# A change to a kernel

A Trainium2 kernel in Tile. Each change is traced through the code before it is run; then its result is given, and at the end why.

## The inputs

From the reference program:

~~~python
D_MODEL = 1024
BATCH = 1
SEQ = 2048
DEPTH = 1
HEAD_DIM = 64
N_HEADS = 8
N_KV_HEADS = 2
GROUP = N_HEADS // N_KV_HEADS
WINDOW = 128
BLOCK = 128
ATTN_SCALE = HEAD_DIM ** -0.5
ATTN_WIDTH = N_HEADS * HEAD_DIM
KV_WIDTH = N_KV_HEADS * HEAD_DIM
CONV_GROUPS = 8
CONV_WIDTH = CONV_GROUPS * 64
CONV_K = 3
IN_WIDTH = ATTN_WIDTH + 2 * KV_WIDTH + 3 * CONV_WIDTH + 2 * D_MODEL
D_FF = 2816
FFN_CONV_K = 3
NORM_EPS = 1e-5
kernel_name = "hybrid_swa_sink_shortconv_gated_convffn"
_drawn_inputs = setup_inputs
def setup_inputs(seed: int = 0) -> dict:
    key = jax.random.key(seed)
    ks = jax.random.split(key, 16)
    f32 = jnp.float32
    def nrm(k, shape, scale):
        return jax.random.normal(k, shape, f32) * scale
    return {
        "x": nrm(ks[0], (BATCH, SEQ, D_MODEL), 1.0),
        "mix_norm": 1.0 + nrm(ks[1], (DEPTH, D_MODEL), 0.02),
        "w_in": nrm(ks[2], (DEPTH, D_MODEL, IN_WIDTH), D_MODEL ** -0.5),
        "b_in": nrm(ks[3], (DEPTH, IN_WIDTH), 0.02),
        "sinks": nrm(ks[4], (DEPTH, N_HEADS), 0.5),
        "conv_w": nrm(ks[5], (DEPTH, CONV_K, CONV_WIDTH), CONV_K ** -0.5),
        "w_attn_branch": nrm(ks[6], (DEPTH, ATTN_WIDTH, D_MODEL), ATTN_WIDTH ** -0.5),
        "w_conv_branch": nrm(ks[7], (DEPTH, CONV_WIDTH, D_MODEL), CONV_WIDTH ** -0.5),
        "w_out": nrm(ks[8], (DEPTH, D_MODEL, D_MODEL), D_MODEL ** -0.5),
        "ffn_norm": 1.0 + nrm(ks[9], (DEPTH, D_MODEL), 0.02),
        "w_up": nrm(ks[10], (DEPTH, D_MODEL, 2 * D_FF), D_MODEL ** -0.5),
        "ffn_conv_w": nrm(ks[11], (DEPTH, FFN_CONV_K, 2 * D_FF), FFN_CONV_K ** -0.5),
        "w_down": nrm(ks[12], (DEPTH, D_FF, D_MODEL), D_FF ** -0.5),
        "final_norm": 1.0 + nrm(ks[13], (D_MODEL,), 0.02),
    }
def setup_inputs(seed=0):
    import zlib
    import numpy as np
    out = dict(_drawn_inputs(seed))
    spreads = {}
    factors = {'mix_norm': 2.742, 'sinks': 64.0, 'ffn_norm': 12.036, 'final_norm': 7.532, 'b_in': 3.412}
    for name, (base, spread) in spreads.items():
        noise = np.random.default_rng([zlib.crc32(name.encode()), seed]).standard_normal(out[name].shape)
        drawn = base * np.exp(spread * noise) if base else spread * noise
        out[name] = __import__('jax').numpy.asarray(drawn.astype(out[name].dtype))
    for name, factor in factors.items():
        out[name] = (out[name] * factor).astype(out[name].dtype)
    return out
~~~

## The kernel

This version passes the check below. Parts that the changes do not touch are left out, as marked.

~~~python
from contextlib import ExitStack
import concourse.bass as bass
import concourse.tile as tile
from concourse import mybir
from concourse._compat import with_exitstack
from concourse.masks import make_identity
F32 = mybir.dt.float32
F32R = mybir.dt.float32r
ALU = mybir.AluOpType
AF = mybir.ActivationFunctionType
AX = mybir.AxisListType
P = 128
S = 2048
D = 1024
T = 512
NCH = S // T
NT = T // P
KD = D // P
NH, HD, G = 8, 64, 4
DFF = 2816
NF = DFF // P
EPS = 1e-5
# ... lines 23 to 102 stand in the diff
    def tick():
        for e in list(later):
            e[0] -= 1
# ... lines 106 to 119 stand in the diff
        nc.tensor.matmul(ps, al, bh, start=False, stop=stop)
# ... lines 121 to 132 stand in the diff
            return ps
        t = tmp(f"r{name}")
        nc.vector.tensor_tensor(out=t, in0=ps, in1=rb, op=ALU.mult)
        return t
    def split(dh, dl, src):
        nc.scalar.copy(out=dh, in_=src)
        nc.vector.tensor_sub(out=dl, in0=src, in1=dh.bitcast(F32))
    def split_bias(dh, dl, src, b):
        nc.scalar.activation(out=dh, in_=src, func=AF.Identity, bias=b)
        nc.vector.scalar_tensor_tensor(out=dl, in0=src, scalar=b, in1=dh.bitcast(F32), op0=ALU.add, op1=ALU.subtract)
    def split_scale(dh, dl, src, g):
        nc.scalar.activation(out=dh, in_=src, func=AF.Copy, scale=g)
        nc.vector.scalar_tensor_tensor(out=dl, in0=src, scalar=g, in1=dh.bitcast(F32), op0=ALU.mult, op1=ALU.subtract)
    def square_sum(acc, src, k):
        if k == 0:
            nc.scalar.activation(out=acc, in_=src, func=AF.Square)
            return
# ... lines 150 to 157 stand in the diff
        parts = [acc, *more]
        for t in range(n):
            for i, a in enumerate(parts):
                nc.tensor.matmul(ps[:, t:t + 1], a[:, t * P:(t + 1) * P], ones, start=i == 0, stop=i == len(parts) - 1)
        ms = p_s.tile([P, NT], F32, name=f"ms{name}", tag="ms")
        r = p_s.tile([P, NT], F32, name=f"r{name}", tag="r")
        nc.vector.tensor_scalar(out=ms[:, :n], in0=ps[:, :n], scalar1=1.0 / D, scalar2=EPS, op0=ALU.mult, op1=ALU.add)
        nc.gpsimd.tensor_tensor(out=r[:, :n], in0=ms[:, :n], in1=nhalf[:, :n], op=ALU.pow)
        return r[:, :n]
    def rstd_row(r, name, copy=True):
        pb = psum(f"rb{name}")
        n = r.shape[-1]
        for t in range(n):
# ... lines 171 to 205 stand in the diff
        return st, xT
    def mixer_inputs(c, xT, st):
        if c:
            nc.scalar.copy(out=kT[:, :, 0:P], in_=kT[:, :, T:T + P].bitcast(F32))
            nc.scalar.copy(out=vt[:, 0, :, :], in_=vt[:, NT, :, :].bitcast(F32))
        q = p_16.tile([P, 2, 4, T], F32R, name=f"q{c}", tag="t16")
        vT = tmp(f"vT{c}")
        rb = None
        def take_k(ps):
            for kv in range(2):
                r = ROWS[kv]
                split_bias(kT[r, kv, P:], kT[r, 2 + kv, P:], ps[r, :], bc[r, I_K:I_K + 1])
                nc.scalar.copy(out=kT[ROWS[1 - kv], kv, P:], in_=kT[r, kv, P:].bitcast(F32))
        def take_v(ps):
            nc.scalar.activation(out=vT, in_=ps, func=AF.Identity, bias=bc[:, I_V:I_V + 1])
        def take_q(j, ps):
            for kv in range(2):
# ... lines 223 to 233 stand in the diff
            p0 = project(c, I_Q, xT, "q0_0")
            r = rstd_tokens(acc, "a0")
            p1 = project(c, I_Q + 1, xT, "q0_1")
            rb = rstd_row(r, "a0")
            take_k(scaled(pk, rb, "k0"))
            take_v(scaled(pv, rb, "v0"))
            take_q(0, scaled(p0, rb, "q0_0"))
            take_q(1, scaled(p1, rb, "q0_1"))
        else:
            take_k(project(c, I_K, xT, f"k{c}"))
            take_v(project(c, I_V, xT, f"v{c}"))
            for j in range(2):
                take_q(j, project(c, I_Q + j, xT, f"q{c}_{j}"))
        take_q(2, project(c, I_Q + 2, xT, f"q{c}_2", rb))
        pv = psum(f"vp{c}")
        for t in range(NT):
            nc.tensor.transpose(pv[:, t * P:(t + 1) * P], vT[:, t * P:(t + 1) * P], ident)
        split(vt[:, 1:, 0::3, :], vt[:, 1:, 1:3, :], pv.rearrange("p (t k d) -> p t k d", t=NT, k=2))
        take_q(3, project(c, I_Q + 3, xT, f"q{c}_3", rb))
        return q, rb
    def scores(c, q, b):
# ... lines 255 to 261 stand in the diff
            for kv in range(2):
                ps = psum(f"sc{c}_{b}_{hp}_{kv}").rearrange("p (h n) -> p h n", h=2)
                for h in range(2):
                    nc.tensor.matmul(ps[:, h, k0:], q[:, kv, hp * 2 + h, qs], kT[:, kv, keys], start=True, stop=False)
                    nc.tensor.matmul(ps[:, h, k0:], q[:, kv, hp * 2 + h, qs], kT[:, 2 + kv, keys], start=False, stop=True)
                nc.vector.scalar_tensor_tensor(out=ss[kv][:, hp * 2:hp * 2 + 2, k0:256], in0=ps[:, :, k0:],
                                               scalar=SCALE, in1=mask[:, None, k0:].to_broadcast([P, 2, 256 - k0]),
                                               op0=ALU.mult, op1=ALU.add)
        for kv in range(2):
            s = ss[kv]
            nm = f"{c}_{b}_{kv}"
            m = p_s.tile([P, G], F32, name=f"m{nm}", tag="m")
            den = p_s.tile([P, G], F32, name=f"den{nm}", tag="den")
            rden = p_s.tile([P, G], F32, name=f"rden{nm}", tag="rden")
            nc.vector.tensor_reduce(out=m, in_=s[:, :, k0:], axis=AX.X, op=ALU.max, negate=True)
            for g in range(G):
                nc.scalar.activation(out=s[:, g, k0:], in_=s[:, g, k0:], func=AF.Exp, bias=m[:, g:g + 1],
                                     accum_out=den[:, g:g + 1])
            nc.vector.reciprocal(out=rden, in_=den)
            nc.vector.tensor_tensor(out=s[:, :, k0:256], in0=s[:, :, k0:256],
                                    in1=rden[:, :, None].to_broadcast([P, G, 256 - k0]), op=ALU.mult)
        return ss
    def weights_to_keys(c, b, ss):
        pts = {}
        for kv in range(2):
            for kb in range(1 if c == 0 and b == 0 else 0, 2):
# ... lines 288 to 294 stand in the diff
    def attend(c, b, pts, attn):
        o = tmp(f"o{c}_{b}")
        for kv in range(2):
            po = psum(f"po{c}_{b}_{kv}")
            mms = [(vt[:, b + kb, 2 * kv:2 * kv + 2, :].rearrange("p a d -> p (a d)"), pt[:, i, :])
                   for (kv_, kb), pt in pts.items() if kv_ == kv for i in range(2)]
            for n, (v, p) in enumerate(mms):
                nc.tensor.matmul(po, v, p, start=n == 0, stop=n == len(mms) - 1)
            mine, other = ROWS[kv], ROWS[1 - kv]
            nc.scalar.copy(out=o[mine, :], in_=po[other, :])
            nc.vector.tensor_tensor(out=o[mine, :], in0=po[mine, :], in1=o[mine, :], op=ALU.add)
        bs = slice(b * P, (b + 1) * P)
        split(attn[:, 0, :, bs], attn[:, 1, :, bs], o.rearrange("p (g t) -> p g t", g=G))
    def conv_tiles(c, xT, rb, conv):
        for ct in range(4):
            ps = project(c, I_CC + ct, xT, f"cc{c}_{ct}", rb)
            cc = tmp(f"ccs{c}_{ct}")
            nc.scalar.activation(out=cc, in_=ps, func=AF.Identity, bias=bc[:, I_CC + ct:I_CC + ct + 1])
            yield
            ps = project(c, I_CX + ct, xT, f"cx{c}_{ct}", rb)
            u = tmp(f"u{c}_{ct}", T + 2)
            if c:
                nc.scalar.copy(out=u[:, 0:2], in_=uh[:, ct, :])
            else:
                nc.gpsimd.memset(u[:, 0:2], 0.0)
            nc.vector.scalar_tensor_tensor(out=u[:, 2:], in0=ps, scalar=bc[:, I_CX + ct:I_CX + ct + 1], in1=cc,
                                           op0=ALU.add, op1=ALU.mult)
# ... lines 322 to 329 left out
            nc.vector.scalar_tensor_tensor(out=y, in0=ps, scalar=bc[:, I_CB + ct:I_CB + ct + 1], in1=y, op0=ALU.add,
                                           op1=ALU.mult)
            split(conv[:, 0, ct, :], conv[:, 1, ct, :], y)
            yield
    def gate(c, i, xT, rb):
        ps = project(c, i, xT, f"g{c}_{i}", rb)
        t = tmp(f"sg{c}_{i}")
        nc.scalar.activation(out=t, in_=ps, func=AF.Sigmoid, bias=bc[:, i:i + 1])
        return t
    def mixer(c, xT, st):
        q, rb = mixer_inputs(c, xT, st)
        attn = p_16.tile([P, 2, 4, T], F32R, name=f"attn{c}", tag="t16")
        conv = p_16.tile([P, 2, 4, T], F32R, name=f"conv{c}", tag="t16")
        fill = conv_tiles(c, xT, rb, conv)
        next(fill)
        ss = scores(c, q, 0)
        for _ in range(3):
            next(fill)
        for b in range(1, NT):
            nxt = scores(c, q, b)
            pts = weights_to_keys(c, b - 1, ss)
            next(fill)
            attend(c, b - 1, pts, attn)
            for _ in range(2 if b < NT - 1 else 1):
                next(fill)
            ss = nxt
        sa = gate(c, I_GA, xT, rb)
# ... lines 357 to 365 stand in the diff
            nsa = gate(c, I_GA + j + 1, xT, rb) if j < 7 else None
            product(pa, wt, range(4), pairs(attn, 4))
# ... lines 368 to 516 stand in the diff
            w_down, final_norm):
    import numpy as np
    f = {k: np.asarray(v) for k, v in locals().items() if k != "np"}
    def heads(a):
        return a.reshape((2, G, HD) + a.shape[1:]).swapaxes(0, 1).reshape(a.shape)
    def cols(a):
        return a.reshape(KD, P, -1, P).transpose(2, 1, 0, 3).reshape(-1, P, 1024)
    def down(g):
        a = f["w_down"][0][GROUPS[g][0] * P:(GROUPS[g][-1] + 1) * P]
        n = FG[g]
        return a.reshape(n, P, n, 8 // n, P).transpose(2, 1, 3, 0, 4).reshape(n, P, 1024)
    w_in0 = f["w_in"][0]
    w_in0 = np.concatenate([heads(w_in0[:, :512].T).T, w_in0[:, 512:]], axis=1)
    b_in0 = np.concatenate([heads(f["b_in"][0][:512]), f["b_in"][0][512:]])
    branch = np.concatenate([heads(f["w_attn_branch"][0]), f["w_conv_branch"][0]], axis=0)
    w = np.concatenate([cols(w_in0), cols(branch), cols(f["w_out"][0]), cols(f["w_up"][0])]
                       + [down(g) for g in range(len(FG))])
    return {
        "x": f["x"][0].reshape(NCH, T, KD, P).transpose(0, 2, 3, 1),
        "w": w,
        "bcol": b_in0.reshape(34, P).T,
        "g1": f["mix_norm"][0].reshape(KD, P).T,
        "g2": f["ffn_norm"][0].reshape(KD, P).T,
        "gf": f["final_norm"].reshape(KD, P).T,
        "cw": f["conv_w"][0].reshape(3, 4, P).transpose(2, 1, 0).reshape(P, 12),
        "fcw": f["ffn_conv_w"][0].reshape(3, 2 * NF, P).transpose(2, 1, 0).reshape(P, 6 * NF),
        "sinks": f["sinks"].reshape(1, NH),
    }
def kernel(**inputs):
# ... lines 546 to 553 left out
    for name in _INS:
        a = _np.ascontiguousarray(laid[name])
        arrays[f"in_{name}_dram"] = a
        args.append(nc.dram_tensor(f"in_{name}_dram", a.shape, _mybir.dt.from_np(a.dtype), kind="ExternalInput").ap())
    for i, (shape, dtype) in enumerate(_OUTS):
        dt = _mybir.dt.from_np(_np.dtype(dtype))
        args.append(nc.dram_tensor(f"out_{i}_dram", shape, dt, kind="ExternalOutput").ap())
# ... lines 561 to 564 left out
~~~

## The check

Each version is built for the chip and then run in the instruction-level simulator with its race detector on. The run must end, and the outputs must be finite and agree with the reference within bounds. A version can fail by a data race, a semaphore race, a deadlock, NaN or inf, wrong values, a read of memory that it has not written, or a refusal by the build. The simulator fills memory that was never written with NaN and refuses most reads of bytes that still belong to an earlier tile. Tile gives a tile its slot at its first write; tiles of one tag take their slots in the order in which the code first writes them, while other ready work may be reordered; a deadlock over slots is found when the kernel is built.

## Change 1, to the kernel above

~~~diff
--- before.py
+++ after.py
@@ -23,80 +23,102 @@
 SCALE = HD ** -0.5
 NEG = -1e30
 ROWS = [slice(0, HD), slice(HD, 2 * HD)]
-FG = [2, 4, 4, 4, 4, 4]
+FG = [4, 4, 4, 4, 4, 2]
 W_IN, W_BR, W_OUT, W_UP, W_DN = 0, 34, 42, 50, 94
 I_Q, I_K, I_V, I_CB, I_CC, I_CX, I_GA, I_GC = 0, 4, 5, 6, 10, 14, 18, 26
 GROUPS = [list(range(sum(FG[:i]), sum(FG[:i + 1]))) for i in range(len(FG))]
 def _dn_tiles(g):
     n = FG[g]
     return [W_DN + GROUPS[g][0] + i for i in range(n)], 8 // n
-def _ffn_steps():
-    steps = [("up", 0, f) for f in GROUPS[0]]
-    for g in range(len(GROUPS)):
-        nxt = GROUPS[g + 1] if g + 1 < len(GROUPS) else []
-        if nxt:
-            steps.append(("up", g + 1, nxt[0]))
-        steps.append(("down", g, None))
-        steps += [("up", g + 1, f) for f in nxt[1:]]
-    return steps
-FFN_STEPS = _ffn_steps()
-def _chunk_order():
+def _mixer_order():
     o = [I_K, I_V] + [I_Q + j for j in range(4)]
     for ct in range(4):
         o += [I_CC + ct, I_CX + ct, I_CB + ct]
     for j in range(8):
         o += [I_GA + j, I_GC + j, W_BR + j]
-    o += [W_OUT + i for i in range(8)]
-    for kind, g, f in FFN_STEPS:
-        o += [W_UP + f, W_UP + NF + f] if kind == "up" else _dn_tiles(g)[0]
+    return o + [W_OUT + i for i in range(8)]
+def _ffn_order():
+    o = []
+    for f in range(NF):
+        o.append(("A", f))
+        if f:
+            o.append(("S4", f - 1))
+        o += [("S21", f), ("S3", f)]
+    o.append(("S4", NF - 1))
+    for g in range(len(GROUPS)):
+        o += _dn_tiles(g)[0]
     return o
 @with_exitstack
 def layer_kernel(ctx: ExitStack, tc: tile.TileContext, x, w, bcol, g1, g2, gf, cw, fcw, sinks, out):
     nc = tc.nc
     const = ctx.enter_context(tc.tile_pool(name="const", bufs=1))
-    p_x = ctx.enter_context(tc.tile_pool(name="xT", bufs=1))
-    p_16 = ctx.enter_context(tc.tile_pool(name="t16", bufs=4))
-    p_wr = ctx.enter_context(tc.tile_pool(name="wr", bufs=2))
+    p_16 = ctx.enter_context(tc.tile_pool(name="t16", bufs=6))
     p_wh = ctx.enter_context(tc.tile_pool(name="wh", bufs=4))
-    p_4 = ctx.enter_context(tc.tile_pool(name="b4", bufs=8))
-    p_t = ctx.enter_context(tc.tile_pool(name="tmp", bufs=7))
-    p_r = ctx.enter_context(tc.tile_pool(name="rows", bufs=1))
     p_s = ctx.enter_context(tc.tile_pool(name="small", bufs=4))
     p_ps = ctx.enter_context(tc.tile_pool(name="ps", bufs=8, space=bass.MemoryType.PSUM))
+    p_d = ctx.enter_context(tc.tile_pool(name="dram", bufs=1, space=bass.MemoryType.DRAM))
+    pool = {}
     def psum(name):
         return p_ps.tile([P, 512], F32, name=name, tag="ps")
     def tmp(name, n=512):
-        return p_t.tile([P, n], F32, name=name, tag="tmp")
-    def load_stage(c):
-        st = p_16.tile([P, KD, T], F32, name=f"xst{c}", tag="t16")
-        for k in range(KD):
-            nc.sync.dma_start(out=st[:, k, :], in_=x[c, k])
-        return st
+        what = "tmp" if "tmp" in pool else "e"
+        return pool[what].tile([P, n], F32, name=name, tag=what)
+    def dram(name, shape, dt=F32):
+        return p_d.tile(shape, dt, name=name, tag=name)
     def load_const(ap, shape, name):
         t = const.tile(shape, F32, name=name)
         nc.sync.dma_start(out=t, in_=ap)
         return t
-    kT = const.tile([P, 4, P + T], F32R, name="kT")
-    vt = const.tile([P, NT + 1, 4, HD], F32R, name="vt")
-    uh = const.tile([P, 4, 2], F32, name="uh")
-    fh = const.tile([P, 2 * NF, 2], F32, name="fh")
-    fe = const.tile([P, 2 * NF, 2], F32, name="fe")
-    nc.gpsimd.memset(uh, 0.0)
-    nc.gpsimd.memset(kT[:, 2:, :].bitcast(F32), 0.0)
-    order = [(c, i) for c in range(NCH) for i in _chunk_order()]
+    h_d = [[dram(f"hd{c}_{k}", [P, T]) for k in range(KD)] for c in range(NCH)]
+    hn_d = [[dram(f"hnd{c}_{k}", [P, T]) for k in range(KD)] for c in range(NCH)]
+    up_d = [[dram(f"upd{d}_{i}", [P, 2, 4, T]) for i in range(7)] for d in range(2)]
+    act_d = [[[dram(f"actd{d}_{n}_{g}", [P, 2, FG[g], T]) for g in range(len(FG))] for n in range(2)]
+             for d in range(2)]
+    order = [(c, i) for c in range(NCH) for i in _mixer_order()] + [(NCH + d, i) for d in range(2) for i in _ffn_order()]
     ready = {}
+    pairs_raw = {}
     state = {"next": 0, "use": 0}
-    LOOK = 2
+    def raw_tile(name):
+        return pool["wr"].tile([P, 1024], F32, name=name, tag="wr")
     def fetch(parts=1):
         n = state["next"]
         state["next"] = n + 1
-        raw = p_wr.tile([P, 1024], F32, name=f"wr{n}", tag="wr")
         ready[n] = t = p_wh.tile([P, 2, 1024], F32R, name=f"wh{n}", tag="wh")
-        for i in range(parts):
-            cut = slice(i * 1024 // parts, (i + 1) * 1024 // parts)
-            nc.sync.dma_start(out=raw[:, cut], in_=w[order[n][1], :, cut])
+        where, i = order[n]
+        if isinstance(i, tuple):
+            yield fetch_sums(t, where, *i)
+            return
+        raw = raw_tile(f"wr{n}")
+        for p in range(parts):
+            cut = slice(p * 1024 // parts, (p + 1) * 1024 // parts)
+            nc.sync.dma_start(out=raw[:, cut], in_=w[i, :, cut])
             split(t[:, 0, cut], t[:, 1, cut], raw[:, cut])
             yield
+    def fetch_sums(t, where, kind, f):
+        lo, hi = slice(0, 512), slice(512, 1024)
+        nm = f"{where}_{f}"
+        if kind == "A":
+            r1, r2 = raw_tile(f"wra{nm}"), raw_tile(f"wrb{nm}")
+            pairs_raw[where, f] = [r1, r2]
+            nc.sync.dma_start(out=r1, in_=w[W_UP + f])
+            nc.sync.dma_start(out=r2, in_=w[W_UP + NF + f])
+            split(t[:, 0, :], t[:, 1, :], r1)
+        elif kind == "S21":
+            r1, r2 = pairs_raw[where, f]
+            s = raw_tile(f"ws{nm}")
+            pairs_raw[where, f].append(s)
+            nc.vector.tensor_tensor(out=s[:, hi], in0=r2[:, lo], in1=r2[:, hi], op=ALU.add)
+            nc.vector.tensor_tensor(out=s[:, lo], in0=s[:, hi], in1=r1[:, lo], op=ALU.add)
+            split(t[:, 0, :], t[:, 1, :], s)
+        elif kind == "S3":
+            r1, r2, s = pairs_raw[where, f]
+            s3 = pool["e"].tile([P, 512], F32, name=f"ws3{nm}", tag="e")
+            nc.vector.tensor_tensor(out=s3, in0=r1[:, lo], in1=r2[:, lo], op=ALU.add)
+            split(t[:, 0, lo], t[:, 1, lo], s3)
+            nc.vector.tensor_tensor(out=r2[:, lo], in0=s[:, lo], in1=r1[:, hi], op=ALU.add)
+        else:
+            r2 = pairs_raw.pop((where, f))[1]
+            split(t[:, 0, :], t[:, 1, :], r2)
     later = []
     def after(n, step):
         later.append([n, step])
@@ -106,14 +128,19 @@
             if e[0] < 0:
                 later.remove(e)
                 e[1]()
-    def weights(c, i):
+    def weights(c, i, look=None):
         tick()
         n = state["use"]
         assert order[n] == (c, i), (order[n], c, i)
         state["use"] = n + 1
-        while state["next"] <= min(n + LOOK, len(order) - 1):
+        look = look or (2 if c < NCH else 3)
+        while state["next"] <= min(n + look, len(order) - 1):
+            if order[state["next"]][0] >= NCH and "e" not in pool:
+                break
             list(fetch())
-        return ready.pop(n).rearrange("p s (k n) -> p s k n", k=KD)
+        return ready.pop(n)
+    def wtile(c, i, look=None):
+        return weights(c, i, look).rearrange("p s (k n) -> p s k n", k=KD)
     def mm3(ps, ah, al, bh, bl, start, stop):
         nc.tensor.matmul(ps, ah, bh, start=start, stop=False)
         nc.tensor.matmul(ps, ah, bl, start=False, stop=False)
@@ -121,12 +148,12 @@
     def product(ps, wt, ws, srcs):
         for n, (wi, src) in enumerate(zip(ws, srcs)):
             mm3(ps, wt[:, 0, wi, :], wt[:, 1, wi, :], src[0], src[1], n == 0, n == len(srcs) - 1)
-    def pairs(t, n):
+    def pairs(t, n=4):
         return [(t[:, 0, k, :], t[:, 1, k, :]) for k in range(n)]
     def project(c, i, xT, name, rb=None):
-        wt = weights(c, i)
+        wt = wtile(c, i)
         ps = psum(name)
-        product(ps, wt, range(KD), pairs(xT, KD))
+        product(ps, wt, range(KD), [x for t in xT for x in pairs(t)])
         return scaled(ps, rb, name)
     def scaled(ps, rb, name):
         if rb is None:
@@ -150,8 +177,12 @@
         sq = tmp("sq")[:, :src.shape[-1]]
         nc.scalar.activation(out=sq, in_=src, func=AF.Square)
         nc.vector.tensor_tensor(out=acc, in0=acc, in1=sq, op=ALU.add)
+    def row_tile(name, tag, bufs=1):
+        if "rows" in pool:
+            return pool["rows"].tile([P, T], F32, name=name, tag=tag, bufs=bufs)
+        return pool["u"].tile([P, 2 * T + 2], F32, name=name, tag="u")[:, :T]
     def new_acc(name):
-        return p_r.tile([P, T], F32, name=name, tag="acc")
+        return row_tile(name, "acc")
     def rstd_tokens(acc, name, more=()):
         ps = psum(f"ss{name}")
         n = acc.shape[-1] // P
@@ -171,35 +202,42 @@
             nc.tensor.transpose(pb[:, t * P:(t + 1) * P], r[:, t:t + 1].to_broadcast([P, P]), ident)
         if not copy:
             return pb[:, :n * P]
-        rb = p_r.tile([P, T], F32, name=f"rbs{name}", tag="rb", bufs=2)
+        rb = row_tile(f"rbs{name}", "rb", 2)
         nc.scalar.copy(out=rb[:, :n * P], in_=pb[:, :n * P])
         return rb[:, :n * P]
     def rstd_later(acc, name, use, n=1):
         after(n, lambda: (lambda r: after(1, lambda: use(rstd_row(r, name))))(rstd_tokens(acc, name)))
-    def norm1_scale(c, st):
+    def norm1_sums(c):
         acc = new_acc(f"acca{c}")
         for k in range(KD):
-            square_sum(acc, st[:, k, :], k)
-        def scale(rb):
-            for k in range(KD):
-                nc.vector.scalar_tensor_tensor(out=st[:, k, :], in0=st[:, k, :], scalar=g1c[:, k:k + 1], in1=rb,
-                                               op0=ALU.mult, op1=ALU.mult)
-        rstd_later(acc, f"a{c}", scale)
-    def norm1_split(c, st):
-        xT = p_x.tile([P, 2, KD, T], F32R, name=f"xnT{c}", tag="xT")
+            t = tmp(f"xs{c}_{k}")
+            nc.sync.dma_start(out=t, in_=x[c, k])
+            square_sum(acc, t, k)
+            yield
+        rows = {}
+        rstd_later(acc, f"a{c}", lambda rb: rows.update(rb=rb))
+        yield rows
+    def norm1_split(c, rows):
+        xT = x_tiles(c)
         for k in range(KD):
-            split(xT[:, 0, k, :], xT[:, 1, k, :], st[:, k, :])
-        return xT
+            t = tmp(f"xn{c}_{k}")
+            nc.sync.dma_start(out=t, in_=x[c, k])
+            nc.vector.scalar_tensor_tensor(out=t, in0=t, scalar=g1c[:, k:k + 1], in1=rows["rb"], op0=ALU.mult,
+                                           op1=ALU.mult)
+            split(xT[k // 4][:, 0, k % 4, :], xT[k // 4][:, 1, k % 4, :], t)
+            yield xT
+    def x_tiles(c):
+        return [p_16.tile([P, 2, 4, T], F32R, name=f"xnT{c}_{i}", tag="t16") for i in range(2)]
     def first_loads():
         st = p_16.tile([P, KD, T], F32, name="xst0", tag="t16")
-        xT = p_x.tile([P, 2, KD, T], F32R, name="xnT0", tag="xT")
+        xT = x_tiles(0)
         fetches = [fetch(4), fetch(4)]
         for k in range(KD):
             if k % 2 == 0:
                 for f in fetches:
                     next(f)
             nc.sync.dma_start(out=st[:, k, :], in_=x[0, k])
-            split_scale(xT[:, 0, k, :], xT[:, 1, k, :], st[:, k, :], g1c[:, k:k + 1])
+            split_scale(xT[k // 4][:, 0, k % 4, :], xT[k // 4][:, 1, k % 4, :], st[:, k, :], g1c[:, k:k + 1])
         for f in fetches:
             list(f)
         list(fetch())
@@ -223,11 +261,11 @@
                 r = ROWS[kv]
                 split_bias(q[r, kv, j, :], q[ROWS[1 - kv], kv, j, :], ps[r, :], bc[r, I_Q + j:I_Q + j + 1])
         if c == 0:
-            wk, wv = weights(c, I_K), weights(c, I_V)
+            wk, wv = wtile(c, I_K), wtile(c, I_V)
             pk, pv = psum("k0"), psum("v0")
             for k in range(KD):
                 for wt, ps in ((wk, pk), (wv, pv)):
-                    mm3(ps, wt[:, 0, k, :], wt[:, 1, k, :], xT[:, 0, k, :], xT[:, 1, k, :], k == 0, k == KD - 1)
+                    mm3(ps, wt[:, 0, k, :], wt[:, 1, k, :], *pairs(xT[k // 4])[k % 4], k == 0, k == KD - 1)
             acc = new_acc("acca0")
             for k in range(KD):
                 square_sum(acc, st[:, k, :], k)
@@ -255,7 +293,7 @@
         k0 = P if c == 0 and b == 0 else 0
         keys = slice(b * P + k0, b * P + 256)
         qs = slice(b * P, (b + 1) * P)
-        ss = [p_4.tile([P, G, 257], F32, name=f"s{c}_{b}_{kv}", tag="b4") for kv in range(2)]
+        ss = [pool["b4"].tile([P, G, 257], F32, name=f"s{c}_{b}_{kv}", tag="b4") for kv in range(2)]
         for kv in range(2):
             nc.scalar.copy(out=ss[kv][:, :, 256], in_=sinkb[:, kv * G:(kv + 1) * G])
         for hp in range(2):
@@ -288,7 +326,7 @@
                 ps = psum(f"pt{c}_{b}_{kv}_{kb}")
                 for g in range(G):
                     nc.tensor.transpose(ps[:, g * P:(g + 1) * P], ss[kv][:, g, kb * P:(kb + 1) * P], ident)
-                pt = p_4.tile([P, 2, T], F32R, name=f"pts{c}_{b}_{kv}_{kb}", tag="b4")
+                pt = pool["b4"].tile([P, 2, T], F32R, name=f"pts{c}_{b}_{kv}_{kb}", tag="b4")
                 split(pt[:, 0, :], pt[:, 1, :], ps)
                 pts[kv, kb] = pt
         return pts
@@ -357,9 +395,11 @@
         pts = weights_to_keys(c, NT - 1, ss)
         sc = gate(c, I_GC, xT, rb)
         attend(c, NT - 1, pts, attn)
+        filler = fillers(c)
         merged = [p_16.tile([P, 2, 4, T], F32R, name=f"mg{c}_{i}", tag="t16") for i in range(2)]
         for j in range(8):
-            wt = weights(c, W_BR + j)
+            wt = wtile(c, W_BR + j)
+            next(filler, None)
             pc, pa = psum(f"brc{c}_{j}"), psum(f"bra{c}_{j}")
             product(pc, wt, range(4, 8), pairs(conv, 4))
             nc.vector.tensor_tensor(out=sc, in0=pc, in1=sc, op=ALU.mult)
@@ -368,149 +408,265 @@
             nc.vector.tensor_tensor(out=sa, in0=pa, in1=sa, op=ALU.mult)
             nc.vector.tensor_tensor(out=sa, in0=sa, in1=sc, op=ALU.add)
             split(merged[j // 4][:, 0, j % 4, :], merged[j // 4][:, 1, j % 4, :], sa)
+            next(filler, None)
             if j < 7:
                 sa, sc = nsa, gate(c, I_GC + j + 1, xT, rb)
         return merged
+    def fillers(c):
+        sums = norm1_sums(c + 1) if c + 1 < NCH else iter(())
+        ups = up_operands(0, (c - 2) * 2, (c - 1) * 2) if c >= 2 else iter(())
+        for i in range(16):
+            if i < 9:
+                rows = next(sums, None)
+                if rows is not None:
+                    next_rows[c + 1] = rows
+            next(ups, None)
+            yield
+        for _ in ups:
+            pass
     def load_h(c):
         hs = []
         for k in range(0, KD, 2):
-            t = p_4.tile([P, 2, T], F32, name=f"h{c}_{k}", tag="b4")
+            t = pool["b4"].tile([P, 2, T], F32, name=f"h{c}_{k}", tag="b4")
             for i in range(2):
                 nc.sync.dma_start(out=t[:, i, :], in_=x[c, k + i])
                 hs.append(t[:, i, :])
         return hs
     def out_proj(c, merged, hs):
-        hT = p_x.tile([P, 2, KD, T], F32R, name=f"hnT{c}", tag="xT")
         acc = new_acc(f"accb{c}")
+        fill = norm1_split(c + 1, next_rows.pop(c + 1)) if c + 1 < NCH else iter(())
+        xT = None
         for j in range(KD):
-            wt = weights(c, W_OUT + j)
+            wt = wtile(c, W_OUT + j)
             ps = psum(f"wo{c}_{j}")
-            product(ps, wt, range(KD), pairs(merged[0], 4) + pairs(merged[1], 4))
+            product(ps, wt, range(KD), pairs(merged[0]) + pairs(merged[1]))
             nc.vector.tensor_tensor(out=hs[j], in0=ps, in1=hs[j], op=ALU.add)
-            split_scale(hT[:, 0, j, :], hT[:, 1, j, :], hs[j], g2c[:, j:j + 1])
+            nc.sync.dma_start(out=h_d[c][j], in_=hs[j])
             square_sum(acc, hs[j], j)
-        return hT, acc
-    def ffn_edges():
-        w3 = fcwc.rearrange("p (f k) -> p f k", k=3)
-        t = p_s.tile([P, 2 * NF], F32, name="fet", tag="fet", bufs=1)
-        nc.vector.tensor_tensor(out=fe[:, :, 0], in0=fh[:, :, 1], in1=w3[:, :, 1], op=ALU.mult)
-        nc.vector.tensor_tensor(out=t, in0=fh[:, :, 0], in1=w3[:, :, 0], op=ALU.mult)
-        nc.vector.tensor_tensor(out=fe[:, :, 0], in0=fe[:, :, 0], in1=t, op=ALU.add)
-        nc.vector.tensor_tensor(out=fe[:, :, 1], in0=fh[:, :, 1], in1=w3[:, :, 0], op=ALU.mult)
-    def ffn_tap(c, ft, u):
-        w3 = [fcwc[:, ft * 3 + k:ft * 3 + k + 1] for k in range(3)]
-        a = tmp(f"a{c}_{ft}")
-        nc.scalar.activation(out=a, in_=u, func=AF.Copy, scale=w3[2])
-        nc.scalar.copy(out=fh[:, ft, :], in_=u[:, T - 2:])
-        nc.vector.scalar_tensor_tensor(out=a[:, 1:], in0=u[:, :T - 1], scalar=w3[1], in1=a[:, 1:], op0=ALU.mult,
-                                       op1=ALU.add)
-        nc.vector.scalar_tensor_tensor(out=a[:, 2:], in0=u[:, :T - 2], scalar=w3[0], in1=a[:, 2:], op0=ALU.mult,
-                                       op1=ALU.add)
-        if c:
-            nc.vector.tensor_tensor(out=a[:, 0:2], in0=a[:, 0:2], in1=fe[:, ft, :], op=ALU.add)
-        return a
-    def ffn(c, hT, acc, hs):
-        if c:
-            ffn_edges()
-        acts, st, xT, rb, facc = {}, None, None, None, None
+            xT = next(fill, None)
+        def norm2(rb):
+            for k in range(KD):
+                nc.vector.scalar_tensor_tensor(out=hs[k], in0=hs[k], scalar=g2c[:, k:k + 1], in1=rb, op0=ALU.mult,
+                                               op1=ALU.mult)
+                nc.sync.dma_start(out=hn_d[c][k], in_=hs[k])
+        if c + 1 < NCH:
+            rstd_later(acc, f"b{c}", norm2)
+        else:
+            norm2(rstd_row(rstd_tokens(acc, f"b{c}"), f"b{c}"))
+        return xT
+    def up_operands(d, first, last):
+        big = "b4" if "b4" in pool else "u"
+        def get(name, tag, dt=F32):
+            return pool[tag].tile([P, 2, T], dt, name=f"{name}{d}_{k}", tag=tag)
+        def out(src, places):
+            n = len(places)
+            hi, lo = (get(f"uo{s}{places[0]}_", big if big == "b4" else "a", F32R)[:, :n, :] for s in "hl")
+            split(hi, lo, src)
+            for i, place in enumerate(places):
+                nc.sync.dma_start(out=up_d[d][place][:, 0, k, :], in_=hi[:, i, :].bitcast(F32))
+                nc.sync.dma_start(out=up_d[d][place][:, 1, k, :], in_=lo[:, i, :].bitcast(F32))
+        for k in range(first, last):
+            b1, b2 = get("ub1_", big), get("ub2_", big)
+            for t, i, n, kk in ((b1, 0, 0, k), (b1, 1, 1, k + 4), (b2, 0, 1, k), (b2, 1, 0, k + 4)):
+                nc.sync.dma_start(out=t[:, i, :], in_=hn_d[2 * d + n][kk])
+            yield
+            t13 = get("ut_", big)
+            nc.vector.tensor_tensor(out=t13, in0=b1, in1=b2[:, 0:1, :].to_broadcast([P, 2, T]), op=ALU.subtract)
+            out(b2[:, 1:2, :], [1])
+            yield
+            nc.vector.scalar_tensor_tensor(out=b2[:, 0, :], in0=b1[:, 1, :], scalar=-1.0, in1=t13[:, 0, :], op0=ALU.mult,
+                                           op1=ALU.subtract)
+            nc.vector.scalar_tensor_tensor(out=b2[:, 1, :], in0=b2[:, 0, :], scalar=-1.0, in1=b2[:, 1, :], op0=ALU.mult,
+                                           op1=ALU.subtract)
+            out(b1, [0, 5])
+            yield
+            out(t13, [3, 4])
+            yield
+            out(b2, [2, 6])
+            yield
+    def load_up(d):
+        ts = []
+        for i in range(7):
+            p = p_16 if i < 6 else pool["x7"]
+            t = p.tile([P, 2, 4, T], F32R, name=f"upx{d}_{i}", tag="t16" if i < 6 else "x7")
+            nc.sync.dma_start(out=t.bitcast(F32), in_=up_d[d][i])
+            ts.append(t)
+        return ts
+    def up(d):
+        c = NCH + d
+        xs = load_up(d)
+        n1, n2 = slice(2, T + 2), slice(T + 2, 2 * T + 2)
+        def mms(bank, wt, half, xi, start, stop):
+            ws = wt[:, :, half * 512:(half + 1) * 512].rearrange("p s (k n) -> p s k n", k=4)
+            for k in range(4):
+                ah, al = ws[:, 0, k, :], ws[:, 1, k, :]
+                bh, bl = xs[xi][:, 0, k, :], xs[xi][:, 1, k, :]
+                nc.tensor.matmul(bank, ah, bh, start=start and k == 0, stop=False, skip_group_check=True)
+                nc.tensor.matmul(bank, ah, bl, start=False, stop=False, skip_group_check=True)
+                nc.tensor.matmul(bank, al, bh, start=False, stop=stop and k == 3, skip_group_check=True)
+        def new_u(f, what):
+            ft = f + (NF if what == "v" else 0)
+            u = pool["u"].tile([P, 2 * T + 2], F32, name=f"u{what}{d}_{f}", tag="u")
+            if d == 0:
+                nc.gpsimd.memset(u[:, 0:2], 0.0)
+            else:
+                nc.scalar.copy(out=u[:, 0:2], in_=fh[:, ft, :])
+            return u
+        def taps(u, f, what):
+            ft = f + (NF if what == "v" else 0)
+            if d == 0:
+                nc.scalar.copy(out=fh[:, ft, :], in_=u[:, 2 * T:])
+            a = pool["a"].tile([P, 2 * T], F32, name=f"a{what}{d}_{f}", tag="a")
+            w3 = [fcwc[:, ft * 3 + k:ft * 3 + k + 1] for k in range(3)]
+            nc.scalar.activation(out=a, in_=u[:, 2:], func=AF.Copy, scale=w3[2])
+            for k in (1, 0):
+                nc.vector.scalar_tensor_tensor(out=a, in0=u[:, k:k + 2 * T], scalar=w3[k], in1=a, op0=ALU.mult,
+                                               op1=ALU.add)
+            return a
+        def finish(p, s4):
+            f = p["f"]
+            mms(p["z"], s4, 0, 5, False, True)
+            nc.vector.tensor_tensor(out=p["g"][:, n2], in0=p["z"], in1=p["g"][:, n2], op=ALU.add)
+            mms(p["x"], s4, 1, 6, False, True)
+            nc.scalar.copy(out=p["v"][:, n1], in_=p["x"])
+            ag = taps(p["g"], f, "g")
+            nc.scalar.activation(out=ag, in_=ag, func=AF.Silu)
+            av = taps(p["v"], f, "v")
+            nc.vector.tensor_tensor(out=av, in0=ag, in1=av, op=ALU.mult)
+            g = next(i for i, fs in enumerate(GROUPS) if f in fs)
+            i = f - GROUPS[g][0]
+            for n in range(2):
+                hi, lo = (pool["e"].tile([P, T], F32R, name=f"ac{s}{d}_{f}_{n}", tag="e") for s in "hl")
+                split(hi, lo, av[:, n * T:(n + 1) * T])
+                nc.sync.dma_start(out=act_d[d][n][g][:, 0, i, :], in_=hi.bitcast(F32))
+                nc.sync.dma_start(out=act_d[d][n][g][:, 1, i, :], in_=lo.bitcast(F32))
+        prev = None
+        for f in range(NF):
+            x_, y_, z_ = (psum(f"up{b}{d}_{f}") for b in "xyz")
+            p = {"f": f, "x": x_, "z": z_, "g": new_u(f, "g")}
+            wt = weights(c, ("A", f))
+            mms(x_, wt, 0, 0, True, False)
+            nc.scalar.copy(out=p["g"][:, n1], in_=x_)
+            mms(y_, wt, 1, 1, True, True)
+            nc.vector.tensor_tensor(out=p["g"][:, n1], in0=y_, in1=p["g"][:, n1], op=ALU.add)
+            if prev:
+                finish(prev, weights(c, ("S4", f - 1)))
+            wt = weights(c, ("S21", f))
+            mms(x_, wt, 0, 2, False, False)
+            nc.scalar.copy(out=p["g"][:, n2], in_=x_)
+            mms(z_, wt, 1, 3, True, False)
+            p["v"] = new_u(f, "v")
+            mms(x_, weights(c, ("S3", f)), 0, 4, False, False)
+            nc.scalar.copy(out=p["v"][:, n2], in_=x_)
+            nc.vector.tensor_tensor(out=p["v"][:, n2], in0=z_, in1=p["v"][:, n2], op=ALU.add)
+            prev = p
+        finish(prev, weights(c, ("S4", NF - 1)))
+    def down(d):
+        c = NCH + d
+        hs = []
+        for n in range(2):
+            t = p_16.tile([P, KD, T], F32, name=f"hr{d}_{n}", tag="t16")
+            for k in range(KD):
+                nc.sync.dma_start(out=t[:, k, :], in_=h_d[2 * d + n][k])
+            hs.append([t[:, k, :] for k in range(KD)])
+        fill = up_operands(1, 0, 4) if d == 0 else iter(())
+        def load_act(g):
+            ts = []
+            for n in range(2):
+                t = p_16.tile([P, 2, FG[g], T], F32R, name=f"act{d}_{n}_{g}", tag="t16")
+                nc.sync.dma_start(out=t.bitcast(F32), in_=act_d[d][n][g])
+                ts.append(t)
+            return ts
+        def one(g, acts, wt, per, j, n, accs):
+            k = FG[g]
+            ps = psum(f"dn{d}_{g}_{j}_{n}")
+            product(ps, wt, range(j % per * k, (j % per + 1) * k), pairs(acts[n], k))
+            nc.vector.tensor_tensor(out=hs[n][j], in0=ps, in1=hs[n][j], op=ALU.add)
+            if accs:
+                square_sum(accs[n], hs[n][j], j)
         last = len(GROUPS) - 1
-        for kind, g, f in FFN_STEPS:
-            if kind == "up":
-                if f == GROUPS[g][0]:
-                    if g == last and c + 1 < NCH:
-                        st = load_stage(c + 1)
-                    acts[g] = p_16.tile([P, 2, 4, T], F32R, name=f"act{c}_{g}", tag="t16")
-                if g == last and f == GROUPS[g][1] and c + 1 < NCH:
-                    norm1_scale(c + 1, st)
-                i = f - GROUPS[g][0]
-                pg = project(c, W_UP + f, hT, f"up{c}_{f}")
-                r = rstd_tokens(acc, f"b{c}") if rb is None else None
-                pu = project(c, W_UP + NF + f, hT, f"up{c}_{NF + f}")
-                if rb is None:
-                    rb = rstd_row(r, f"b{c}")
-                ga = ffn_tap(c, f, scaled(pg, rb, f"ug{c}_{f}"))
-                nc.scalar.activation(out=ga, in_=ga, func=AF.Silu)
-                va = ffn_tap(c, NF + f, scaled(pu, rb, f"uv{c}_{f}"))
-                nc.vector.tensor_tensor(out=va, in0=ga, in1=va, op=ALU.mult)
-                split(acts[g][:, 0, i, :], acts[g][:, 1, i, :], va)
+        nxt = load_act(0)
+        for g in range(len(GROUPS)):
+            acts = nxt
+            if g < last:
+                nxt = load_act(g + 1)
+            tiles, per = _dn_tiles(g)
+            if g < last:
+                for ti, i in enumerate(tiles):
+                    wt = wtile(c, i)
+                    for j in range(ti * per, (ti + 1) * per):
+                        for n in range(2):
+                            one(g, acts, wt, per, j, n, None)
+                    next(fill, None)
                 continue
-            act, n = acts.pop(g), FG[g]
-            tiles, per = _dn_tiles(g)
-            if g == last and c == NCH - 1:
-                down_last(c, act, [weights(c, wi) for wi in tiles], per, hs)
-                continue
-            if g == last:
-                xT = norm1_split(c + 1, st)
-                facc = new_acc(f"accf{c}")
-            srcs = pairs(act, n)
-            at_once = 2 if g == last else 1
-            for t0 in range(0, len(tiles), at_once):
-                outs = []
-                for ti in range(t0, t0 + at_once):
-                    wt = weights(c, tiles[ti])
-                    outs += [(ti * per + jj, jj, wt, psum(f"dn{c}_{g}_{ti * per + jj}")) for jj in range(per)]
-                for ks in ((range(n - 1), (n - 1,)) if g == last else (range(n),)):
-                    for j, jj, wt, ps in outs:
-                        for k in ks:
-                            mm3(ps, wt[:, 0, jj * n + k, :], wt[:, 1, jj * n + k, :], *srcs[k], k == 0, k == n - 1)
-                for j, jj, wt, ps in outs:
-                    nc.vector.tensor_tensor(out=hs[j], in0=ps, in1=hs[j], op=ALU.add)
-                    if g == last:
-                        square_sum(facc, hs[j], j)
-        if facc is not None:
-            rstd_later(facc, f"f{c}", lambda rb: store(c, hs, rb, slice(0, T)), 2)
-        return xT
-    def down_last(c, act, wts, per, hs):
-        n, H = 8 // per, T // 2
-        for half in range(2):
-            ts = slice(half * H, (half + 1) * H)
-            acc = new_acc(f"accf{c}_{half}")[:, :H]
-            for j in range(KD):
-                tick()
-                ps = psum(f"dl{half}_{j}")[:, :H]
-                product(ps, wts[j // per], range(j % per * n, (j % per + 1) * n), [(a[:, ts], e[:, ts]) for a, e in
-                                                                               pairs(act, n)])
-                nc.vector.tensor_tensor(out=hs[j][:, ts], in0=ps, in1=hs[j][:, ts], op=ALU.add)
-                if j < KD - 1 or half == 0:
-                    square_sum(acc, hs[j][:, ts], j)
-            if half == 0:
-                rstd_later(acc, f"f{c}_0", lambda rb, ts=ts: store(c, hs, rb, ts))
-        sq = tmp("sq")[:, :H]
-        nc.scalar.activation(out=sq, in_=hs[-1][:, ts], func=AF.Square)
-        store(c, hs, rstd_row(rstd_tokens(acc, f"f{c}_1", [sq]), f"f{c}_1", copy=False), ts)
+            for _ in fill:
+                pass
+            accs = [new_acc(f"accf{d}_{n}") for n in range(2)]
+            wts = [wtile(c, i, 2) for i in tiles]
+            for n in range(2):
+                for j in range(KD):
+                    if n:
+                        tick()
+                    one(g, acts, wts[j // per], per, j, n, accs)
+                if n == 0:
+                    rstd_later(accs[0], f"f{d}_0", lambda rb: store(2 * d, hs[0], rb, slice(0, T)))
+            if d == 0:
+                rstd_later(accs[1], f"f{d}_1", lambda rb: store(2 * d + 1, hs[1], rb, slice(0, T)))
+            else:
+                store(2 * d + 1, hs[1], rstd_row(rstd_tokens(accs[1], f"f{d}_1"), f"f{d}_1", copy=False), slice(0, T))
     def store(c, hs, rb, ts):
         for k in range(KD):
-            o = tmp(f"out{c}_{k}")[:, :ts.stop - ts.start]
+            o = pool["e"].tile([P, T], F32, name=f"out{c}_{k}", tag="e")
             nc.vector.scalar_tensor_tensor(out=o, in0=hs[k][:, ts], scalar=gfc[:, k:k + 1], in1=rb, op0=ALU.mult,
                                            op1=ALU.mult)
             nc.sync.dma_start(out=out[c, k, :, ts], in_=o)
+    next_rows = {}
+    fh = const.tile([P, 2 * NF, 2], F32, name="fh")
     g1c = load_const(g1, [P, KD], "g1c")
-    stage, xT = first_loads()
-    bc = load_const(bcol, [P, 34], "bc")
-    g2c = load_const(g2, [P, KD], "g2c")
-    gfc = load_const(gf, [P, KD], "gfc")
-    cwc = load_const(cw, [P, 12], "cwc")
-    fcwc = load_const(fcw, [P, 3 * 2 * NF], "fcwc")
-    sinkb = load_const(sinks.to_broadcast([P, NH]), [P, NH], "sinkb")
-    ident = const.tile([P, P], F32, name="ident")
-    make_identity(nc, ident)
-    ones = const.tile([P, 1], F32, name="ones")
-    nc.gpsimd.memset(ones, 1.0)
-    nhalf = const.tile([P, NT], F32, name="nhalf")
-    nc.gpsimd.memset(nhalf, -0.5)
-    mask = const.tile([P, 256], F32, name="mask")
-    nc.gpsimd.memset(mask, 0.0)
-    nc.gpsimd.affine_select(out=mask, in_=mask, pattern=[[-1, 256]], compare_op=ALU.is_ge, fill=NEG, base=128,
-                            channel_multiplier=1)
-    nc.gpsimd.affine_select(out=mask, in_=mask, pattern=[[1, 256]], compare_op=ALU.is_gt, fill=NEG, base=0,
-                            channel_multiplier=-1)
-    for c in range(NCH):
-        merged = mixer(c, xT, stage)
-        hs = load_h(c)
-        hT, acc = out_proj(c, merged, hs)
-        xT = ffn(c, hT, acc, hs)
-    while later:
-        tick()
+    with ExitStack() as mix:
+        def mpool(name, bufs):
+            return mix.enter_context(tc.tile_pool(name=name, bufs=bufs))
+        cm = mpool("cm", 1)
+        pool.update(wr=mpool("wr", 2), b4=mpool("b4", 8), tmp=mpool("tmp", 7), rows=mpool("rows", 1))
+        kT = cm.tile([P, 4, P + T], F32R, name="kT")
+        vt = cm.tile([P, NT + 1, 4, HD], F32R, name="vt")
+        uh = cm.tile([P, 4, 2], F32, name="uh")
+        nc.gpsimd.memset(uh, 0.0)
+        nc.gpsimd.memset(kT[:, 2:, :].bitcast(F32), 0.0)
+        stage, xT = first_loads()
+        bc = load_const(bcol, [P, 34], "bc")
+        g2c = load_const(g2, [P, KD], "g2c")
+        gfc = load_const(gf, [P, KD], "gfc")
+        cwc = load_const(cw, [P, 12], "cwc")
+        fcwc = load_const(fcw, [P, 3 * 2 * NF], "fcwc")
+        sinkb = load_const(sinks.to_broadcast([P, NH]), [P, NH], "sinkb")
+        nc.scalar.activation(out=fcwc[:, 3 * NF:], in_=fcwc[:, 3 * NF:], func=AF.Copy, scale=-1.0)
+        ident = const.tile([P, P], F32, name="ident")
+        make_identity(nc, ident)
+        ones = const.tile([P, 1], F32, name="ones")
+        nc.gpsimd.memset(ones, 1.0)
+        nhalf = const.tile([P, NT], F32, name="nhalf")
+        nc.gpsimd.memset(nhalf, -0.5)
+        mask = cm.tile([P, 256], F32, name="mask")
+        nc.gpsimd.memset(mask, 0.0)
+        nc.gpsimd.affine_select(out=mask, in_=mask, pattern=[[-1, 256]], compare_op=ALU.is_ge, fill=NEG, base=128,
+                                channel_multiplier=1)
+        nc.gpsimd.affine_select(out=mask, in_=mask, pattern=[[1, 256]], compare_op=ALU.is_gt, fill=NEG, base=0,
+                                channel_multiplier=-1)
+        for c in range(NCH):
+            merged = mixer(c, xT, stage)
+            hs = load_h(c)
+            xT = out_proj(c, merged, hs)
+        pool.clear()
+    with ExitStack() as ffn:
+        def fpool(name, bufs):
+            return ffn.enter_context(tc.tile_pool(name=name, bufs=bufs, reuse_waits="tile"))
+        pool.update(x7=fpool("x7", 1), wr=fpool("wrf", 4), e=fpool("e", 4), u=fpool("u", 3), a=fpool("a", 2))
+        for d in range(2):
+            up(d)
+            down(d)
+        while later:
+            tick()
 _INS = ["x", "w", "bcol", "g1", "g2", "gf", "cw", "fcw", "sinks"]
 _OUTS = [((NCH, KD, P, T), "float32")]
 def _layout(x, mix_norm, w_in, b_in, sinks, conv_w, w_attn_branch, w_conv_branch, w_out, ffn_norm, w_up, ffn_conv_w,
~~~

### Trace

**1. The diff, hunk by hunk.**
- Constants: `FG` becomes `[4,4,4,4,4,2]`. `_mixer_order` and `_ffn_order` replace the chunk order.
- Pools: `t16` has 6 slots and `wh` 4. `wr`, `b4`, `tmp`, `rows` and `cm` are open only in the mixer phase; `x7`(1), `wr`(4), `e`(4), `u`(3), `a`(2) only in the FFN phase. DRAM tiles `h_d`, `hn_d`, `up_d`, `act_d` are new.
- `fetch_sums` forms weight sums. `weights` gains `look` and stops at the phase border.
- `row_tile` takes `acc` and `rb` from tag `u` in the FFN phase.
- Norm 1 is split into `norm1_sums` and `norm1_split`. `fillers` interleaves the `norm1_sums` part of that work.
- `out_proj` writes `h_d` and `hn_d`. `up_operands`, `load_up`, `up` and `down` form a seven-product scheme over two chunks.
- The value half of `fcwc` is negated.

**2. Is the algebra right?** Let A11,A12 = r1 lo,hi and A21,A22 = r2 lo,hi. B11,B21 come from chunk 0 and B12,B22 from chunk 1. The weights are s_hi=A21+A22, s_lo=s_hi+A11, s3=A11+A21, and r2_lo=s_lo+A12. Places: 0=B11, 1=B21, 3=B11−B12, 4=B22−B12, 2=−(B22+B11−B12), 6=−place2−B21, 5=B22. Value n2 = A11B11 + s_lo·p2 + s3·p4 + s_hi·p3 reduces to −(A21B12+A22B22). The sign is cancelled by `scale=-1.0` on `fcwc[:, 3 * NF:]`. Gate n1 is A11B11+A12B21. The values hold.

**3. Are PSUM partial reads sound?** Bank `x_` starts at A, is copied, and continues with `start=False`. The Trainium skill's PSUM page allows a synchronised read of a partial sum within a group, and, with matmuls like these, bits are cleared only at the first one's flag. Only `x_`'s group uses its bank. Live banks are at most x,z of f−1 and x,y,z of f: 5 of 8.

**4. Weight slots.** At use n, tiles n..n+3 exist with 4 `wh` slots. Each returned tile is consumed before the next `weights` call in `up`. The last down group holds two, with look 2: n..n+3, again 4. The `wr` tiles at A of f are r2(f−1), r1(f), r2(f); S4 frees the first, then s(f) comes. Four slots suffice.

**5. Mixer space.** In bytes, padded to 32: t16 98304, wh 32768, wr 8192, b4 8×4128=33024, tmp 7×2080=14560, rows 6144, cm 16416, const 1824, small 640. The sum is 211872 against about 208 KiB, so it fits by about 1,000.

**6. Mixer `t16` slots.** xst0, two xnT, q, attn, conv make 6. Before `mg` is written, xst0 and q have had their last reads, giving two xnT, attn, conv, two mg = 6. This closes.

**7. Mixer delayed work.** `rstd_later` with n=1 runs `rstd_tokens` on the second tick and its use on the fourth. `norm2(c)` therefore runs at the Q1 fetch of chunk c+1, before any `b4` score tile. `rows["rb"]` is set four ticks after filler step 8, at j=4, well before `out_proj`. `hn_d[0]` and `hn_d[1]` are complete before `fillers(2)`. `hn_d[3]` is written at once. Up operands for d=0 cover k 0..1 at c=2 and 2..3 at c=3; d=1 covers 0..3 in `down(0)`. All `up_d` bytes are written before `load_up`.

**8. `up(0)`, tag `u`.** Its first writes go ug0, uv0, ug1, then `finish(0)` reads ug0 and uv0, then uv1. The peak is 3, exactly the pool. No delayed row tile exists during `up(0)`, since `later` is empty after the mixer.

**9. `down(0)`.** `t16` holds hr0_0, hr0_1, two acts, two next acts: 6. `up_operands(1, 0, 4)` uses b1, b2, t13 in `u`, and hi, lo in `a`. The fill is drained before `accs` is made. `u` then receives accf0_0, accf0_1, and, during the n=1 loop of 8 ticks, rbsf0_0. The store for chunk 0 completes there.

**10. Which work crosses into `up(1)`?** At d=0 the last statement is `rstd_later(accs[1], ..., lambda rb: store(2 * d + 1, hs[1], rb, ...))`. Its ticks all lie in `up(1)`:
- f=0: `new_u(0,"g")`, then tick 1 at A0.
- tick 2 at S21: `rstd_tokens`, the last read of accf0_1. Then `new_u(0,"v")`.
- tick 3 at S3.
- f=1: `p = {"f": f, ..., "g": new_u(f, "g")}` comes first, writing `u[:, 0:2]` by `nc.scalar.copy` from `fh`. Only then `weights(c, ("A", f))` makes tick 4, which runs `rstd_row`, whose `row_tile` takes a `u` tile, and then `store`.

The first writes in tag `u` are therefore ug1_0, uv1_0, ug1_1, rbsf0_1. Three slots hold the first three.

**11. Can rbsf0_1 get a slot before finish(0)?** ug1_0 is still to be read in `finish(0)` at `in1=p["g"][:, n2]`, and uv1_0 is still to be written at `p["v"][:, n1]`. ug1_1 lasts until `finish(1)`. So rbsf0_1 needs `finish(0)`.

**12. Can finish(0) run without the store?** Its first matmuls are `mms(p["z"], s4, 0, 5, False, True)`, which read `xs[5]`, the sixth `t16` tile of `load_up(1)`. The six slots hold hr0_1 and upx1_0..4. The latter are read for every f to 21, so none frees early. upx1_5 needs hr0_1's slot. `xs[6]` has its own pool and is not the obstacle.

**13. When is hr0_1 released?** Only after `store` reads `hs[k][:, ts]` with `in1=rb`, where rb is rbsf0_1 (copy=True). The cycle is: rbsf0_1 waits for ug1_0 or uv1_0; these wait for `finish(0)`; that waits for upx1_5; that waits for hr0_1; that waits for the store, which reads rbsf0_1. Moving other ready work cannot help, since first writes of one tag keep their order, so rbsf0_1 cannot precede ug1_1.

**14. Does d=1 add more?** The last chunk uses `copy=False` and a PSUM row, so no `u` tile is needed there. The cycle sits only at the 0→1 transition.

**15. Weighing.** The arithmetic, DRAM coverage, mixer slots and space close. The slot cycle across `u` (3) and `t16` (6) holds on every schedule and needs no timing. The forecast is a deadlock that the build finds.

Verdict before the run: it deadlocks (chance of passing: 5 in 100).

### Result

The version deadlocked.

~~~text
DeadlockException: Deadlock detected!
Tile rbsf0_1_14360 (needed by I-14361, InstTensorCopy from kernel.py::206) is waiting for a slot of tag 'u' of pool 'u' (bufs=3); all of that tag's slots are held by ug1_0_14250, ug1_1_14353, uv1_0_14328.
Tile upx1_5_14243 (needed by I-14244, InstDMACopy from kernel.py::492) is waiting for a slot of tag 't16' of pool 't16' (bufs=6); all of that tag's slots are held by hr0_1_12598, upx1_0_14233, upx1_1_14235, upx1_2_14237, upx1_3_14239, upx1_4_14241.
Tile wrb5_2_14420 (needed by I-14422, InstDMACopy from kernel.py::104) is waiting for a slot of tag 'wr' of pool 'wrf' (bufs=4); all of that tag's slots are held by wra5_1_14259, wra5_2_14419, wrb5_1_14260, ws5_1_14331.
If the tiles on a line above must be live at the same time, raise bufs= for their tag or give some of them another tag.
  line 717, in kernel: with _tile.TileContext(nc) as tc:
~~~

## Trying a fix

Steps 10 to 13 found this. `rbsf0_1` waits on `u` (3 slots: `ug1_0`, `uv1_0`, `ug1_1`), and `upx1_5` on `t16` (6 slots, `hr0_1` among them). The `wrb5_2` line (`wr`, 4 slots) follows, its weight stream being stalled. The repair must finish chunk 1's store without a late `u` tile.

~~~diff
--- before.py
+++ after.py
@@ -611,8 +611,5 @@
                 if n == 0:
                     rstd_later(accs[0], f"f{d}_0", lambda rb: store(2 * d, hs[0], rb, slice(0, T)))
-            if d == 0:
-                rstd_later(accs[1], f"f{d}_1", lambda rb: store(2 * d + 1, hs[1], rb, slice(0, T)))
-            else:
-                store(2 * d + 1, hs[1], rstd_row(rstd_tokens(accs[1], f"f{d}_1"), f"f{d}_1", copy=False), slice(0, T))
+            store(2 * d + 1, hs[1], rstd_row(rstd_tokens(accs[1], f"f{d}_1"), f"f{d}_1", copy=False), slice(0, T))
     def store(c, hs, rb, ts):
         for k in range(KD):
~~~

Both halves now store before `up(d + 1)` begins, with the row in PSUM, so `rbsf0_1` disappears and `hr0_1` frees for `upx1_5`. In `down(0)`, `u` holds `accf0_0`, `accf0_1` and `rbsf0_0`, three slots. The eight output tiles pass through `e` before `ws3` of f=0. One PSUM input per VectorE instruction is legal. No space is added. What remains is a hidden fault in `up(1)`, `down(1)` or the values, none of which has yet run. Chance of passing: 86 in 100.

The patched version passed the check.

The run confirms that the immediate store with a PSUM row lets the build finish and the values agree in the simulator; the patched version was not run on a chip. The patch cures the fault and gives up delaying chunk 1's normalisation into `up(1)`. The demand that the repair "must finish chunk 1's store without a late `u` tile" is too strong: with a fourth slot in `u`, the late row tile need not wait for `ug1_0`, `uv1_0` or `ug1_1`, and this cycle is broken too. Of the two halves, only the second has its row in PSUM; the first still copies its row into a `u` tile, `rbsf0_0` in `down(0)`.

## Why change 1 failed

The rule comes from the stated Tile behaviour: a tile takes its slot at its first write, and first writes of one tag keep code order. A delayed callback may therefore not queue for a slot behind tiles whose release depends on its own reads. Before the change the row tiles came from `p_r` under tags `acc` and `rb`, which no activation tile shared, so a delayed row tile never queued behind one.

On a chip. The build stops while the instructions are being ordered, so no program exists and nothing reaches a chip.

The trace in hindsight. The forecast was right, and steps 10 to 13 decided it.

Step 14 is false in "no `u` tile is needed there": only the row copy is spared. `new_acc` still takes `accf1_1` from tag `u` for the last chunk. The conclusion that the cycle sits at the 0 to 1 transition stands.

The mixer sum of 211872 bytes, the 5 PSUM banks and the seven-product algebra recount correctly, and the pass of the patched version supports them in the simulator. The trace did not foresee the stalled `wr` line; it follows from the same block and is no fault of the 4 slots.

To carry over. When a delayed callback crosses into the next phase and takes a tile there, count ticks to place its first write among that tag's others. Then check whether the tiles ahead of it need a slot that only the callback's own reads release.
